# A change to a kernel

A Trainium2 kernel in raw Bass. Each change is traced through the code before it is run; then its result is given, and at the end why.

## The inputs

From the reference program:

~~~python
D_MODEL = 2048
BATCH = 1
SEQ = 512
DEPTH = 1
DEC_BATCH = 8
DEC_SEQ = 1
PAST_LEN = 2048
PAGE_SIZE = 128
ATTN_V_DIM = 128
ATTN_HEADS = (D_MODEL // 2) // ATTN_V_DIM
ATTN_QK_DIM = ATTN_V_DIM // 2
ATTN_WIDTH = ATTN_HEADS * ATTN_V_DIM
QK_WIDTH = ATTN_HEADS * 2 * ATTN_QK_DIM
SSM_WIDTH = D_MODEL - ATTN_WIDTH
SSM_CH = 16
SSM_GROUPS = SSM_WIDTH // SSM_CH
SSM_STATE = 64
MIX_WIDTH = ATTN_WIDTH + SSM_WIDTH
IN_WIDTH = 2 * QK_WIDTH + ATTN_WIDTH + SSM_WIDTH
DT_MIN = 1e-3
DT_MAX = 1e-1
PEER_HEADS = 8
PEER_TOPK = 16
PEER_NKEYS = 128
PEER_EXPERTS = PEER_NKEYS * PEER_NKEYS
PEER_QDIM = 256
PEER_HALF = PEER_QDIM // 2
PEER_BLOCK = 128
Q_BLOCK = 128
ROPE_THETA = 10000.0
EPS = 1e-6
NEG_INF = -1e30
kernel_name = 'hybrid_diffattn_s5_peer_decode_step'
~~~

The reference program's inputs, by name, type and shape:

~~~text
x_prompt: float32 [1, 512, 2048]
x_sample: float32 [8, 1, 2048]
cache_k: float32 [1, 160, 128, 8, 128]
cache_v: float32 [1, 160, 128, 8, 128]
state_ssm_re: float32 [1, 8, 64, 64]
state_ssm_im: float32 [1, 8, 64, 64]
page_table: int32 [8, 16]
g_mix: float32 [1, 2048]
w_in: float32 [1, 2048, 4096]
lambda_q1: float32 [1, 64]
lambda_k1: float32 [1, 64]
lambda_q2: float32 [1, 64]
lambda_k2: float32 [1, 64]
g_sub: float32 [1, 128]
ssm_a_re: float32 [1, 64, 64]
ssm_a_im: float32 [1, 64, 64]
ssm_log_dt: float32 [1, 64]
ssm_b_re: float32 [1, 64, 64, 16]
ssm_b_im: float32 [1, 64, 64, 16]
ssm_c_re: float32 [1, 64, 16, 64]
ssm_c_im: float32 [1, 64, 16, 64]
ssm_d: float32 [1, 64, 16]
w_glu: float32 [1, 1024, 1024]
b_glu: float32 [1, 1024]
w_out: float32 [1, 2048, 2048]
g_ffn: float32 [1, 2048]
peer_w_q: float32 [1, 2048, 2048]
peer_sub_keys: float32 [1, 8, 2, 128, 128]
peer_u: float32 [1, 16384, 2048]
peer_v: float32 [1, 16384, 2048]
g_final: float32 [2048]
~~~

## The kernel

This version passes the check below. Parts that the changes do not touch are left out, as marked.

~~~python
from contextlib import ExitStack
import math
import numpy as np
import concourse.bass as bass
from concourse import mybir
F32 = mybir.dt.float32
F32R = mybir.dt.float32r
I32 = mybir.dt.int32
U32 = mybir.dt.uint32
ALU = mybir.AluOpType
ACT = mybir.ActivationFunctionType
AX = mybir.AxisListType
ds = bass.ds
P = 128
D = 2048
KT = D // P
NS, NT = 8, 512
T = NS + NT
HALVES = ((0, 264), (264, 256))
H = 8
# ... lines 21 to 39 left out
SB = 8
KEEP = 4 * (2 * GP * CH + 2 * 9 * GP + 9 * GP + 2 * (SB + 1) * GP + (SB + 1) * GP + 4 * GP)
class Chain:
    def __init__(self, eng, sem):
        self.eng, self.sem, self.base, self.n = eng, sem, 0, 0
    def __call__(self, ins):
        self.n += 1
        ins.then_inc(self.sem, 1)
        self.eng.wait_ge(self.sem, self.base + self.n)
# ... lines 49 to 54 left out
def common(nc, ctx, ins, outs):
# ... lines 56 to 59 left out
    def at(name, shape, dt=F32, off=None):
        size = int(np.prod(shape[1:])) * 4
        size = (size + 31) // 32 * 32
        if off is None:
            off = m.top = (m.top + 31) // 32 * 32
            m.top += size
        assert off + size <= nc.sbuf_usable_end, (name, off, size, nc.sbuf_usable_end)
        t = nc.alloc_sbuf_tensor_at(name, shape, dt, offset=off)
        m.end = off + size
        return t
    m.at = at
    m.sem = lambda n: ctx.enter_context(nc.semaphore(n))
# ... lines 72 to 86 left out
    m.acc = ctx.enter_context(nc.psum_tensor("acc", [P, 2, 2, 512], F32))
    m.aux = ctx.enter_context(nc.psum_tensor("aux", [P, 4, 512], F32))
    m.raw_in = [m.sem(f"raw_in{s}") for s in range(2)]
    m.hi_done = m.sem("hi_done"); m.lo_done = m.sem("lo_done"); m.mm_done = m.sem("mm_done"); m.acc_free = m.sem("acc_free")
    m.x2_stored = m.sem("x2_stored")
    m.acts_stored = [m.sem(f"acts_stored{s}") for s in range(2)]
    m.first_acts_in, m.first_gates_in = m.sem("first_acts_in"), m.sem("first_gates_in")
    m.gelu_ready, m.gelu_hi, m.gelu_lo = m.sem("gelu_ready"), m.sem("gelu_hi"), m.sem("gelu_lo")
# ... lines 95 to 99 left out
def split_hi(m, act, u, s, pair, used=None):
    act.wait_ge(m.raw_in[s], pair * 16 + 16)
    act.wait_ge(*(used or (m.mm_done, u + 1)))
    act.activation(m.wh[s][:, :, :], m.raw[s][:, :, :], ACT.Copy).then_inc(m.hi_done, 1)
# ... lines 104 to 126 left out
        mm = pe.matmul(o, m.wl[s][:, k, :], rhs_hi[:, k, c0:c0 + n], start=False, stop=(k == k_range[-1]))
# ... lines 128 to 154 left out
def stage_a(nc, m, ins, outs):
    at, sem = m.at, m.sem
# ... lines 157 to 178 left out
    Z = {n: sem("z_" + n) for n in "params_in bc_in cc_in exps_ready exponents_ready angles_ready sines_ready powers_ready input_ready steps_ready e_made qq_made chain".split()}
    e_stored, qq_stored = [sem(f"z_e{j}") for j in range(2)], [sem(f"z_q{j}") for j in range(2)]
    sq = at("sq", [P, 4, T], F32, off=m.top - 4 * T * 4)
    g_in, t_in, c_in, x_in = sem("g_in"), sem("t_in"), sem("c_in"), [sem(f"x_in{j}") for j in range(4)]
    sq_ready, sq_used, hh_ready, hl_ready = sem("sq_ready"), sem("sq_used"), sem("hh_ready"), sem("hl_ready")
    sq_summed, total = sem("sq_summed"), tt[:, 3, :]
    rt_ready, tables, z_done, zero_done, q_ready = sem("rt_ready"), sem("tables"), sem("z_done"), sem("zero_done"), sem("q_ready")
    l_in, lam_sums, lam_exps, lam_done, pad_done = sem("l_in"), sem("lam_sums"), sem("lam_exps"), sem("lam_done"), sem("pad_done")
    st_z, kp_in, kp_used = [sem(f"st_z{j}") for j in range(4)], [sem(f"kp_in{j}") for j in range(RING)], sem("kp_used")
    keys = ins["cache_k"]
    with nc.Block() as block:
# ... lines 190 to 238 left out
        def _(act):
            act.wait_ge(g_in, 16)
            for k in range(KT):
                if k % 4 == 0:
                    act.wait_ge(x_in[k // 4], 16)
                act.activation(m.hh[:, k, :], m.xt[:, k, :], ACT.Copy, scale=m.gains[:, 0, k:k + 1]).then_inc(hh_ready, 1)
# ... lines 245 to 272 left out
            for t in range(N_IN):
# ... lines 274 to 276 left out
                if t == 0:
                    act.wait_ge(Z["params_in"], 48)
                    act.activation(f(3), f(2), ACT.Exp).then_inc(Z["exps_ready"], 1)
                if t == 1:
                    act.wait_ge(Z["exponents_ready"], 1)
                    act.activation(f(6), f(4), ACT.Exp).then_inc(Z["exps_ready"], 1)
# ... lines 283 to 349 left out
        def _(dve):
            def remainder(u):
                dve.wait_ge(m.hi_done, u + 1)
                dve.tensor_tensor(m.wl[u][:, :, :], m.raw[u][:, :, :], m.wh[u][:, :, :].bitcast(F32), ALU.subtract).then_inc(m.lo_done, 1)
            dve.wait_ge(g_in, 16)
            dve.wait_ge(m.lo_done, 2)
            for k in range(KT):
                dve.wait_ge(hh_ready, k + 1)
                dve.scalar_tensor_tensor(m.hl[:, k, :], m.xt[:, k, :], m.gains[:, 0, k:k + 1], m.hh[:, k, :].bitcast(F32), ALU.mult, ALU.subtract).then_inc(hl_ready, 1)
# ... lines 359 to 361 left out
            for k in range(KT):
# ... lines 363 to 365 left out
                else:
                    dve.wait_ge(sq_used, k)
                    dve.tensor_tensor(total, total, sq[:, k % 4, :], ALU.add).then_inc(sq_used, 1)
# ... lines 369 to 380 left out
            def rope(t, kept, between=None):
# ... lines 382 to 394 left out
                for x in range(2):
                    if r >= 1:
                        dve.wait_ge(st_z[x], 16 * r)
                    dve.tensor_tensor(zo[x][:, :], tt[:, 2 * x, :], tt[:, 2 * x + 1, :], ALU.add if x else ALU.subtract).then_inc(z_done, 1)
# ... lines 399 to 433 left out
            def exponents():
                dve.wait_ge(Z["params_in"], 48)
                dve.wait_ge(Z["exps_ready"], 1)
# ... lines 437 to 456 left out
            def all_powers():
                dve.wait_ge(Z["angles_ready"], 1)
                dve.wait_ge(Z["sines_ready"], 2)
                dve.wait_ge(Z["exps_ready"], 2)
# ... lines 461 to 466 left out
            def input_matrix():
# ... lines 468 to 480 left out
                cplx(dve, ch, bb[:, 1, :, :], fr[0], bc[:, 1, :, :], fr[1], bc[:, 0, :, :], tb, ALU.add).then_inc(Z["input_ready"], 1)
# ... lines 482 to 494 left out
            def input_steps(q):
# ... lines 496 to 498 left out
                cplx(dve, ch, eb[q % 2][:, 0, :, :, :], coeffs(bb[:, 0], g0, PPQ, CL), spread(pw[:, 0], g0, PPQ, CL), coeffs(bb[:, 1], g0, PPQ, CL), spread(pw[:, 1], g0, PPQ, CL),
                     tr2[:, :, :, :], ALU.subtract).then_inc(Z["e_made"], 1)
                dve.wait_ge(Z["e_made"], 2 * q + 1)
                cplx(dve, ch, eb[q % 2][:, 1, :, :, :], coeffs(bb[:, 0], g0, PPQ, CL), spread(pw[:, 1], g0, PPQ, CL), coeffs(bb[:, 1], g0, PPQ, CL), spread(pw[:, 0], g0, PPQ, CL),
                     tr2[:, :, :, :], ALU.add).then_inc(Z["e_made"], 1)
                dve.wait_ge(Z["e_made"], 2 * q + 2)
            def output_steps(k):
# ... lines 506 to 513 left out
                first, second = (pw[:, 0], pw[:, 1]) if r == 0 else (npw, pw[:, 0])
                cplx(dve, ch, qo[k % 2][:, :, :, :], coeffs(cc[:, 0], g0, ng, 9), spread(first, g0, ng, 9), coeffs(cc[:, 1], g0, ng, 9), spread(second, g0, ng, 9), qt[:, :, :, :], ALU.subtract).then_inc(Z["qq_made"], 1)
# ... lines 516 to 524 left out
            dve.tensor_reduce(m.lam[:, 0:2], lamp[:, :, :], AX.X, ALU.add).then_inc(lam_sums, 1)
# ... lines 526 to 532 left out
            dve.tensor_tensor(m.lam[:, 4:5], m.lam[:, 3:4], m.lam[:, 2:3], ALU.subtract).then_inc(lam_done, 1)
            dve.wait_ge(lam_done, 2)
            dve.tensor_scalar(m.lam[:, 4:5], m.lam[:, 4:5], -LAM0, None, ALU.add).then_inc(lam_done, 1)
# ... lines 536 to 560 left out
def stage_m(nc, m, ins, outs):
    at, sem = m.at, m.sem
# ... lines 563 to 594 left out
    S = {n: sem("m_" + n) for n in ("params_in bc_in state_in masks_in consts_in new_token_in ug_zero ug_in exps_ready exponents_ready sines_ready angles_ready powers_ready input_matrix_ready row_ready "
# ... lines 596 to 598 left out
    q_in = [sem(f"m_qin{j}") for j in range(2)]
    vp_in = [sem(f"m_vpin{j}") for j in range(VR)]
    ug_in, e_in, qq_in = ([sem(f"m_{n}{q}") for q in range(QP)] for n in ("ugin", "ein", "qqin"))
# ... lines 602 to 605 left out
    rows = lambda i, n: hv[:, i:i + SB * (n - 1) + 1:SB, :, :]
# ... lines 607 to 615 left out
    with nc.Block() as block:
# ... lines 617 to 702 left out
        def _(act):
            def load_head(h):
                for n, t in enumerate((m.qT, m.kT, m.vT)):
                    act.dma_start(qkv[:, h % 2, n, :], t[h, :, NS:T]).then_inc(q_in[h % 2], 16)
# ... lines 707 to 713 left out
            act.activation(stT[:, PAST:PAST + 1], m.acc[:, 1, 0, 0:1], ACT.Exp, bias=dsm[:, 1:2], scale=0.125).then_inc(S["softmax_exps"], 1)
            for slot, (h, step) in enumerate(slots):
                s = h % 2
                if step == 0:
# ... lines 718 to 720 left out
                    act.activation(vtok[:, s, :, :].rearrange("p a b -> p (a b)"), m.aux[:, 0, :], ACT.Copy).then_inc(S["turn_kept"], 1)
# ... lines 722 to 729 left out
                if 1 <= step <= 4:
# ... lines 731 to 734 left out
                    act.activation(wT[:, q % 2, 0:q + 1, :].rearrange("p a b -> p (a b)"), m.aux[:, 0, 0:128 * (q + 1)], ACT.Copy).then_inc(S["turn_kept"], 1)
                if step >= 2:
                    q, it = step - 2, 4 * h + step - 2
                    act.wait_ge(S["out_done"], it + 1)
                    act.activation(ot[:, h, NS + 128 * q:NS + 128 * q + 128], m.aux[:, 1, 0:128], ACT.Copy).then_inc(S["out_kept"], 1)
                if step == 4:
# ... lines 741 to 743 left out
                    act.activation(pvs[:, :], m.aux[:, 2, :], ACT.Copy).then_inc(S["sums_kept"], 1)
                if step == 5:
                    act.wait_ge(S["picked"], h + 1)
                    act.activation(ot[:, :, h], m.aux[:, 1, 256:256 + H], ACT.Copy).then_inc(S["pick_kept"], 1)
# ... lines 748 to 750 left out
                if slot in E_SLOT:
# ... lines 752 to 755 left out
                    for n in range(4):
# ... lines 757 to 761 left out
                        act.activation(dst[:, :, NC:NC + 1], src[:, :, NC - 1:NC], ACT.Copy).then_inc(S["ring_kept"], 1)
# ... lines 763 to 798 left out
                if slot in GELU_HI:
                    for tile in range(4 * GELU_HI[slot], 4 * GELU_HI[slot] + 4):
                        act.wait_ge(m.gelu_ready, tile + 1)
                        act.activation(gh[:, tile, :], yg[:, tile, :], ACT.Copy).then_inc(m.gelu_hi, 1)
# ... lines 803 to 805 left out
        def _(pe):
# ... lines 807 to 811 left out
            pe.matmul(m.acc[:, 1, 0, 0:1], qk2[:, :, :, :].rearrange("p a b n -> p (a b n)"), m.ones[:, 0:1], start=True, stop=True).then_inc(S["new_score"], 1)
            for slot, (h, step) in enumerate(slots):
# ... lines 814 to 816 left out
                if step < 4:
# ... lines 818 to 823 left out
                    mm.then_inc(S["scored"], 1)
# ... lines 825 to 936 left out
        def _(dve):
# ... lines 938 to 957 left out
            for slot, (h, step) in enumerate(slots):
                if step < 4:
                    q, it = step, 4 * h + step
                    dve.wait_ge(S["scored"], it + 1)
# ... lines 962 to 973 left out
                if slot == 0:
                    for j in range(2):
                        dve.wait_ge(S["weights_done"], j + 1)
                        dve.tensor_copy(wtk[:, 8 * j:8 * j + 8, :].rearrange("p j n -> p (j n)"), m.acc[:, 1, j, :]).then_inc(S["weights_kept"], 1)
# ... lines 978 to 1003 left out
                for j in FIX_SLOT.get(slot, ()):
                    dve.wait_ge(S["carried"], 1)
                    advance(dve, ch, rows(SB, SB - 1), rows(SB + j, SB - 1), j, SB - 1, w1, w2)
# ... lines 1007 to 1013 left out
                if slot - 1 in ROWS_SLOT:
                    q = ROWS_SLOT[slot - 1]
                    dve.wait_ge(S["ring_kept"], RING_ROWS[q] + 4)
                    dve.tensor_tensor(km[:, :, 0:CH], km[:, :, 0:CH], de[:, :, :], ALU.add).then_inc(S["first_added"], 1)
                if slot in GELU_LO:
                    for tile in range(2 * GELU_LO[slot], 2 * GELU_LO[slot] + 2):
                        dve.wait_ge(m.gelu_hi, tile + 1)
                        dve.tensor_tensor(gl[:, tile, :], yg[:, tile, :], gh[:, tile, :].bitcast(F32), ALU.subtract).then_inc(m.gelu_lo, 1)
                for u, part in GLU_REST.get(slot, ()):
                    k = slice(4 * part, 4 * part + 4)
                    dve.wait_ge(m.hi_done, u + 1)
                    x = dve.tensor_tensor(m.wl[u % 2][:, k, :], m.raw[u % 2][:, k, :], m.wh[u % 2][:, k, :].bitcast(F32), ALU.subtract)
# ... lines 1026 to 1028 left out
            ch(dve.tensor_tensor(ot[:, :, 0:NS], ot[:, :, 0:NS], nv[:, :, :], ALU.add))
# ... lines 1030 to 1032 left out
def stage_d(nc, m, ins, outs):
    at, sem = m.at, m.sem
# ... lines 1035 to 1037 left out
    sq = at("sq2", [P, 4, T]); stg = at("stg", [P, 2, 2, T]); rs = at("head_rs", [H, T]); bgl = at("bgl", [P, 8]); gsub = at("gsub", [P, 2])
# ... lines 1039 to 1041 left out
    S = {n: sem("d_" + n) for n in "const_in x_in row_ready head_squared head_summed head_root root_inverse head_spread head_scaled gain_ready heads_hi heads_lo glu_tile glu_kept sigmoid_ready mixed mixed_hi mixed_lo squares_ready squares_added residual_added".split()}
    with nc.Block() as block:
# ... lines 1044 to 1068 left out
        def _(act):
            act.wait_ge(S["const_in"], 32)
            for n in range(N_GLU):
                u = U_GLU + n
                for j, (t, hf) in enumerate(GLU_TILES):
# ... lines 1074 to 1077 left out
                    act.activation(stg[:, n % 2, t, c0:c0 + w], m.acc[:, t, hf, 0:w], ACT.Sigmoid, bias=bgl[:, 2 * n + t:2 * n + t + 1]).then_inc(S["glu_kept"], 1)
# ... lines 1079 to 1086 left out
                if n == N_GLU - 1:
                    for h in HEADS_SPLIT[n]:
                        act.wait_ge(S["head_scaled"], 2 * h + 2)
                        act.activation(m.hh[:, h, :], ot[:, h, :], ACT.Copy).then_inc(S["heads_hi"], 1)
                for t in range(2):
                    act.wait_ge(S["mixed"], 2 * n + t + 1)
                    act.activation(m.hh[:, 8 + 2 * n + t, :], yg[:, 2 * n + t, :], ACT.Copy).then_inc(S["mixed_hi"], 1)
                if n < N_GLU - 1:
                    for h in HEADS_SPLIT[n]:
                        act.wait_ge(S["head_scaled"], 2 * h + 2)
                        act.activation(m.hh[:, h, :], ot[:, h, :], ACT.Copy).then_inc(S["heads_hi"], 1)
# ... lines 1098 to 1105 left out
        def _(pe):
# ... lines 1107 to 1119 left out
            for n in range(N_GLU):
                u, s = U_GLU + n, n % 2
                pe.wait_ge(m.lo_done, u + 3)
                for j, (t, hf) in enumerate(GLU_TILES):
                    if n >= 1:
                        pe.wait_ge(S["glu_kept"], 4 * (n - 1) + j + 1)
                    (c0, w), o = HALVES[hf], m.acc[:, t, hf, 0:HALVES[hf][1]]
# ... lines 1127 to 1141 left out
            for k in range(KT):
                pe.wait_ge(S["heads_lo"] if k < 8 else S["mixed_lo"], k % 8 + 1)
                for hf, (c0, w) in enumerate(HALVES):
                    o = m.acc[:, 0, hf, 0:w]
# ... lines 1146 to 1157 left out
        def _(dve):
# ... lines 1159 to 1169 left out
            def mixed_low(j):
                dve.wait_ge(S["mixed_hi"], j + 1)
                dve.tensor_tensor(m.hl[:, 8 + j, :], yg[:, j, :], m.hh[:, 8 + j, :].bitcast(F32), ALU.subtract).then_inc(S["mixed_lo"], 1)
# ... lines 1173 to 1176 left out
            def head_low(h):
                dve.wait_ge(S["heads_hi"], h + 1)
                dve.tensor_tensor(m.hl[:, h, :], ot[:, h, :], m.hh[:, h, :].bitcast(F32), ALU.subtract).then_inc(S["heads_lo"], 1)
# ... lines 1180 to 1199 left out
            with dve.Fori(0, N_OUT // 2) as i:
                for s in range(2):
                    dve.wait_ge(m.mm_done, i * 2 + (U_OUT + s + 3))
                    for hf, (c0, n) in enumerate(HALVES):
                        x = m.xt[:, ds(i * 2 + s, 1), c0:c0 + n].rearrange("p a n -> p (a n)")
                        x = dve.tensor_tensor(x, x, m.acc[:, s, hf, 0:n], ALU.add)
                    x.then_inc(S["residual_added"], 1)
                    dve.wait_ge(S["residual_added"], i * 2 + (s + 1))
                    dve.sem_inc(m.acc_free, 1)
                    dve.wait_ge(S["squares_ready"], i * 2 + (s + 1))
                    dve.wait_ge(S["squares_added"], i * 2 + (s + 2))
                    dve.tensor_tensor(total, total, sq[:, s, :], ALU.add).then_inc(S["squares_added"], 1)
TK = 16
HK = H * TK
NA = P
ND = T - NA
DT, DW = 4, ND // 4
ROWS = (NA,) + (DW,) * DT
BW = 28
NB = ND // BW
BB = BW // 4
NEG = -3.0e38
GRP, NG = 4, 32
GW = 4
# ... lines 1224 to 1230 stand in the diff
    sc = at("sc", [P, 2, 1 + DT, 2, P]); vals = at("vals", [P, 1 + DT, H * 2, TK])
    wk = at("wk", [P, 1 + DT, 2, P]); cand = at("cand", [P, 1 + DT, TK * TK]); wc = at("wc", [P, 1 + DT, TK * TK])
    assert m.end <= m.x0 + KT * T * 4
    ug = [at(f"ug{j}", [P, D], F32, off=m.x0 + j * D * 4) for j in range(GW)]
# ... lines 1235 to 1240 stand in the diff
    act0 = at("act0", [P, HK]); g0 = at("g0", [P, HK]); p0 = at("p0", [P, 2, HK]); pf = at("pf", [P, HK])
    tpa = at("tpa", [P, HK], U32); sm = at("esm", [P, 1 + DT, 2, H])
    first = m.top
    idx = at("idx", [P, 1 + DT, H * 2, TK], U32); tv = at("tv", [P, 1 + DT, H, TK]); tp = at("tp", [P, 1 + DT, H, TK], U32)
    idf = at("idf", [P, H * 2, TK]); iota = at("iota", [P, P]); eq = at("eq", [P, HK // 2, TK]); rs = at("rs2", [P, T])
    m.first_acts = at("a40", [P, GRP, ND], off=first); m.first_gates = at("g40", [P, NB, GRP, BW], off=first + GRP * ND * 4)
    m.first_end = first + 2 * GRP * ND * 4
    assert m.first_end <= m.top
    ast = at("ast", [P, 2, ND]); gt = at("gt", [P, 3, ND])
    u0 = m.top
# ... lines 1251 to 1257 stand in the diff
    choice_of = {15 + 8 * j: j for j in range(DT)}
    piece_of = {(11, 16, 24)[j - 1] + (1, 2, 2)[j - 1] * part: (j, part) for j in range(1, DT) for part in range(4)}
    with nc.Block() as block:
        @block.sync
        def _(sp):
            sp.dma_start(keysT[:, :, :], ins["keys_t"][:, :, :]).then_inc(S["keys_in"], 16)
            sp.dma_start(iota[:, :], ins["iota"][:, :]).then_inc(S["iota_in"], 16)
            with sp.Fori(0, (N_PQ + N_EXP) // 2) as i:
                for s in range(2):
                    load_unit(m, sp, i * 2 + (U_PQ + s + 2), s)
            for s in range(2):
                sp.wait_ge(m.acts_stored[s], 16 * GRP // 2)
            sp.dma_start(m.first_acts[:, :, :], m.aD[0:GRP, :, :].rearrange("e p n -> p e n")).then_inc(m.first_acts_in, 16)
            sp.wait_ge(S["gates_stored"], 16 * NB)
            sp.dma_start(m.first_gates[:, :, :, :].rearrange("p b e n -> p b (e n)"), m.gD[:, :, 0:GRP, :].rearrange("b p e n -> p b (e n)")).then_inc(m.first_gates_in, 16)
        @block.gpsimd
        def _(pool):
            with pool.Fori(0, N_PQ // 2) as i:
                for s in range(2):
                    split_lo(m, pool, i * 2 + (U_PQ + s + 2), s)
            for e in range(N_EXP):
                u = U_EXP_U + e
                split_lo(m, pool, u + 2, u % 2)
                for k in range(gathers_by(e), gathers_by(e + 1)):
                    if k == 0:
                        pool.wait_ge(S["idx_ready"], 1)
                    if k >= GW:
                        pool.wait_ge(S["dotted"], k - GW + 1)
# ... lines 1286 to 1288 left out
        def _(act):
            for h, (c0, n) in enumerate(HALVES):
                act.activation(rs[:, c0:c0 + n], m.aux[:, h, 0:n], ACT.Sqrt, bias=m.eps[:, 0:1], scale=1.0 / D).then_inc(S["root_ready"], 1)
            def keep_tokens(g):
                act.wait_ge(S["tok_turned"], 4 * g + 4)
                act.activation(htok[:, 512 * g:512 * g + 512], m.aux[:, 2 + g % 2, :], ACT.Copy).then_inc(S["tok_kept"], 1)
            for k in range(KT):
                act.wait_ge(S["h_ready"], k + 1)
                act.activation(m.hh[:, k, :], m.xt[:, k, :], ACT.Copy).then_inc(S["h_hi"], 1)
# ... lines 1298 to 1300 left out
            def keep_scores(i):
                for s in range(2):
                    act.wait_ge(S["scored"], 2 * i + s + 1)
                    if i >= 2:
                        act.wait_ge(S["head_taken"], i - 1)
                    act.activation(sc[0:DW, i % 2, 1:1 + DT, s, :], m.aux[0:DW, 2 * s, :].rearrange("p (t n) -> p t n", t=DT), ACT.Copy)
                    act.activation(sc[:, i % 2, 0, s, :], m.aux[:, 2 * s + 1, 0:P], ACT.Copy).then_inc(S["scores_kept"], 1)
            act.wait_ge(m.x2_stored, 16 * KT)
            for j in range(N_PQ):
# ... lines 1310 to 1312 left out
                if j >= 2:
                    act.wait_ge(S["scored"], j - 1)
                else:
                    act.wait_ge(S["h_lo"], KT)
                    act.wait_ge(S["tok_turned"], KT)
                for hf, (c0, w) in enumerate(HALVES):
                    x = act.activation(stg[:, j % 2, c0:c0 + w], m.acc[:, j % 2, hf, 0:w], ACT.Copy)
                x.then_inc(S["query_ready"], 1)
                act.wait_ge(S["query_ready"], j + 1)
# ... lines 1322 to 1325 left out
            for e in range(N_EXP):
                u, s = U_EXP_U + e, e % 2
                split_hi(m, act, u + 2, s, (u + 2) // 2, (m.mm_done, u + 3))
                if e >= 2:
                    act.wait_ge(st[s], 16 * (e // 2))
                act.activation(ast[:, s, :], m.acc[:, s, 0, 0:ND], ACT.Gelu_apprx_tanh).then_inc(m.acc_free, 1)
                act.wait_ge(m.acc_free, u + 3)
                act.dma_start(m.aD[e, :, :], ast[:, s, :]).then_inc(st[s], 16)
                if e == 0:
                    keep_scores(H - 1)
                    act.wait_ge(S["scores_kept"], 2 * H)
                    act.wait_ge(S["tok_kept"], 4)
                    act.wait_ge(S["iota_in"], 16)
                    act.activation(m.acc[:, 1, 1, 0:P], iota[:, :], ACT.Copy).then_inc(S["iota_placed"], 1)
                    for g in range(4):
                        act.activation(m.aux[:, g, :], htok[:, 512 * g:512 * g + 512], ACT.Copy).then_inc(S["h_placed"], 1)
                if e == 5:
                    act.wait_ge(S["best_shifted"], 1 + DT)
                    act.activation(tv[:, 0, :, :], tv[:, 0, :, :], ACT.Exp).then_inc(S["exps_ready"], 1)
                    act.activation(tv[0:DW, 1:1 + DT, :, :], tv[0:DW, 1:1 + DT, :, :], ACT.Exp).then_inc(S["exps_ready"], 1)
# ... lines 1346 to 1351 stand in the diff
                    b = batch_of[e]
                    blk, n = b // BB, b % BB
                    act.wait_ge(S["spread_done"], b + 1)
                    if n == 0:
                        if blk >= 2:
# ... lines 1357 to 1364 stand in the diff
            act.wait_ge(S["dotted"], HK)
            act.activation(act0[:, :], act0[:, :], ACT.Gelu_apprx_tanh).then_inc(S["dots_gelu"], 1)
            act.wait_ge(S["gates_stored"], 16 * NB)
        @block.tensor
        def _(pe):
            def first_queries():
                pe.wait_ge(m.lo_done, U_PQ + 4)
                pe.wait_ge(m.acc_free, U_PQ + 2)
                for k in range(KT):
                    pe.wait_ge(S["h_hi"], k + 1)
                    if k % 4 == 0 and k >= 8:
                        pe.wait_ge(S["tok_kept"], k // 4 - 1)
                    pe.transpose(m.aux[:, 2 + (k // 4) % 2, P * (k % 4):P * (k % 4) + P], m.xt[:, k, 0:NA], m.ident[:, :]).then_inc(S["tok_turned"], 1)
                    for j in range(2):
                        for h, (c0, n) in enumerate(HALVES):
                            o = m.acc[:, j, h, 0:n]
                            pe.matmul(o, m.wh[j][:, k, :], m.hh[:, k, c0:c0 + n], start=(k == 0), stop=False)
                            pe.matmul(o, m.wl[j][:, k, :], m.hh[:, k, c0:c0 + n], start=False, stop=False)
                for j in range(2):
                    for k in range(KT):
                        pe.wait_ge(S["h_lo"], k + 1)
                        for h, (c0, n) in enumerate(HALVES):
                            mm = pe.matmul(m.acc[:, j, h, 0:n], m.wh[j][:, k, :], m.hl[:, k, c0:c0 + n], start=False, stop=(k == KT - 1))
                    mm.then_inc(m.mm_done, 1)
            def scores(i, first=False):
                for s in range(2):
                    pe.wait_ge(S["query_ready"], i * 2 + (s + 1))
                    if not first:
                        pe.wait_ge(S["scores_kept"], i * 2 + (s - 1))
                    key = keysT[:, ds(i * 2 + s, 1), :].rearrange("p a n -> p (a n)")
                    pe.matmul(m.aux[:, 2 * s + 1, 0:P], stg[:, s, 0:NA], key, start=True, stop=True)
                    for t in range(DT):
                        mm = pe.matmul(m.aux[0:DW, 2 * s, P * t:P * t + P], stg[:, s, NA + DW * t:NA + DW * t + DW], key, start=True, stop=True)
                    mm.then_inc(S["scored"], 1)
            def dense(e, s):
                u = e + U_EXP_U
                pe.wait_ge(m.lo_done, u + 3)
                pe.wait_ge(m.acc_free, u + 1)
                o = m.acc[:, s, 0, 0:ND]
                for k in range(KT):
                    pe.matmul(o, m.wh[s][:, k, :], m.hh[:, k, NA:T], start=(k == 0), stop=False)
                    pe.matmul(o, m.wh[s][:, k, :], m.hl[:, k, NA:T], start=False, stop=False)
                    mm = pe.matmul(o, m.wl[s][:, k, :], m.hh[:, k, NA:T], start=False, stop=(k == KT - 1))
                mm.then_inc(m.mm_done, 1)
            def turn_choice(j, ready, side):
                pe.wait_ge(S["choice_ready"], ready)
                if side is not None:
                    pe.wait_ge(S["side_kept"], side)
                for x in range(3):
                    mm = pe.transpose(m.acc[:, 0, 1, DW * x:DW * x + DW], gx[0:DW, j * 3 + x, 0:P], m.ident[0:DW, 0:DW])
                mm.then_inc(S["choice_turned"], 1)
# ... lines 1416 to 1424 stand in the diff
            pe.wait_ge(S["tok_kept"], 4)
            unit_matmuls(m, pe, U_PQ + 2, 0, m.hh, m.hl, 0)
            scores(0, True)
            unit_matmuls(m, pe, U_PQ + 3, 1, m.hh, m.hl, 1)
            with pe.Fori(0, H - 2) as i:
                unit_matmuls(m, pe, i * 2 + (U_PQ + 4), 0, m.hh, m.hl, 0)
                scores(i + 1)
                unit_matmuls(m, pe, i * 2 + (U_PQ + 5), 1, m.hh, m.hl, 1)
            dense(0, 0)
            scores(H - 1)
            dense(1, 1)
            with pe.Fori(0, 7) as i:
                for s in range(2):
                    dense(i * 2 + (s + 2), s)
            turn_choice(0, 1, None)
            for i in range(3):
                for n in range(8):
                    dense(i * 8 + (16 + n), n % 2)
                    if n < BB:
                        spread(n, i * BB + n, i * 8 + (n + 1))
                turn_choice(i + 1, i + 2, i * 8 + 8)
            with pe.Fori(0, NB - 3) as i:
                for n in range(8):
                    dense(i * 8 + (40 + n), n % 2)
                    if n < BB:
                        spread(n, i * BB + (3 * BB + n), i * BB + (25 + n))
        @block.vector
        def _(dve):
            count = [0]
            def done(ins):
                count[0] += 1
                ins.then_inc(S["chain"], 1)
                return count[0]
            def after(n):
                dve.wait_ge(S["chain"], n)
            def ch(ins):
                after(done(ins))
            dve.wait_ge(S["root_ready"], 2)
            ch(dve.reciprocal(rs[:, :], rs[:, :]))
            dve.wait_ge(m.x2_stored, 16 * KT)
            for k in range(KT):
                dve.scalar_tensor_tensor(m.xt[:, k, :], m.xt[:, k, :], m.gains[:, 1, k:k + 1], rs[:, :], ALU.mult, ALU.mult).then_inc(S["h_ready"], 1)
            for k in range(KT):
                dve.wait_ge(S["h_hi"], k + 1)
                dve.tensor_tensor(m.hl[:, k, :], m.xt[:, k, :], m.hh[:, k, :].bitcast(F32), ALU.subtract).then_inc(S["h_lo"], 1)
            def choose(h):
                dve.wait_ge(S["scores_kept"], 2 * h + 2)
# ... lines 1472 to 1489 left out
                pairs = [done(dve.tensor_tensor(cand[0:n, t, :].rearrange("p (a b) -> p a b", a=TK),
                                                vals[0:n, t, 2 * h, :].unsqueeze(2).broadcast_to([n, TK, TK]),
                                                vals[0:n, t, 2 * h + 1, :].unsqueeze(1).broadcast_to([n, TK, TK]), ALU.add)) for t, n in tiles]
# ... lines 1493 to 1509 left out
                dve.sem_inc(S["head_taken"], 1)
            def find_keys(t, out, part):
# ... lines 1512 to 1522 left out
                half = slice(HK // 2 * g, HK // 2 * (g + 1))
                ch(dve.tensor_tensor(eq[0:n, :, :], pf[0:n, half].unsqueeze(2).broadcast_to([n, HK // 2, TK]), iota[0:n, 0:TK].unsqueeze(1).broadcast_to([n, HK // 2, TK]), ALU.is_equal))
                e4 = eq[0:n, :, :].rearrange("p (h k) j -> p h k j", h=H // 2)
                ch(dve.tensor_tensor(e4, e4, il[:, 4 * g:4 * g + 4, c, :].unsqueeze(2).broadcast_to([n, H // 2, TK, TK]), ALU.mult))
                ch(dve.tensor_reduce(out(c)[:, half], eq[0:n, :, :], AX.X, ALU.add))
            def shift(t):
                n = ROWS[t]
                ch(dve.tensor_copy(sm[0:n, t, 0, :], tv[0:n, t, :, 0]))
                dve.tensor_tensor(tv[0:n, t, :, :], tv[0:n, t, :, :], sm[0:n, t, 0, :].unsqueeze(2).broadcast_to([n, H, TK]), ALU.subtract).then_inc(S["best_shifted"], 1)
            def weigh(t, out):
                n = ROWS[t]
                ch(dve.tensor_reduce(sm[0:n, t, 0, :], tv[0:n, t, :, :], AX.X, ALU.add))
                ch(dve.reciprocal(sm[0:n, t, 1, :], sm[0:n, t, 0, :]))
                ch(dve.tensor_tensor(out.rearrange("p (h k) -> p h k", h=H), tv[0:n, t, :, :], sm[0:n, t, 1, :].unsqueeze(2).broadcast_to([n, H, TK]), ALU.mult))
            def offer_choice(j, part):
                if part == 0:
                    weigh(1 + j, gx[0:DW, 3 * j, 0:P])
                find_keys(1 + j, lambda c: gx[0:DW, 3 * j + 1 + c, 0:P], part)
                if part == 3:
                    dve.sem_inc(S["choice_ready"], 1)
            def dot(k):
                if k == 0:
                    dve.wait_ge(S["h_placed"], 4)
                dve.wait_ge(ug_in[k % GW], 16 * (k // GW) + 16)
                dve.scalar_tensor_tensor(ug[k % GW][:, :], ug[k % GW][:, :], 1.0, m.aux[:, :, :].rearrange("p a n -> p (a n)"), ALU.mult, ALU.mult,
                                         accum_out=act0[:, k:k + 1]).then_inc(S["dotted"], 1)
            def one_hots(b):
                n = b % BB
                if b == 0:
                    dve.wait_ge(S["iota_placed"], 1)
                if n == 0 and b > 0:
                    dve.wait_ge(S["spread_done"], b)
                elif b >= 2:
                    dve.wait_ge(S["spread_done"], b - 1)
# ... lines 1557 to 1565 stand in the diff
                find_keys(0, lambda c: p0[:, c, :], part)
            ch(dve.scalar_tensor_tensor(pf[:, :], p0[:, 0, :], float(P), p0[:, 1, :], ALU.mult, ALU.add))
            dve.tensor_copy(m.idx0[:, :], pf[:, :]).then_inc(S["idx_ready"], 1)
# ... lines 1569 to 1592 stand in the diff
            dve.wait_ge(S["dots_gelu"], 1)
            ch(dve.tensor_tensor(m.w0[:, :], act0[:, :], g0[:, :], ALU.mult))
def sums_by(j):
    return min(HK, max(0, (j - 2) * 14 // 13))
def rows_by(j):
    return min(HK, j * 14 // 13)
def stage_f(nc, m, ins, outs):
    at, sem = m.at, m.sem
    m.top = m.x0 + KT * T * 4
    a4 = [m.first_acts, at("a41", [P, GRP, ND])]
    g4 = [m.first_gates, at("g41", [P, NB, GRP, BW])]
    vh = [at(f"vh{s}", [P, GRP, ND], F32R) for s in range(2)]
    vl = [at(f"vl{s}", [P, GRP, ND], F32R) for s in range(2)]
    y_sb = at("y_sb", [P, D])
    assert m.end <= m.x0 + 3 * KT * T * 4
    m.top = m.first_end
    sq = at("sq3", [P, 4, T]); rs = at("rs3", [P, T])
    vg = [at(f"vg{j}", [P, D]) for j in range(GW)]
    y_tok = m.aux[:, :, :].rearrange("p a n -> p (a n)")
    S = {n: sem("g_" + n) for n in "ain1 gin1 weighed first_weighed weighed_hi first_hi weighed_lo first_lo sum_added tile_done rows_added y_kept y_turned squares_ready squares_added squares_summed root_ready out_ready out_stored".split()}
    ain, gin, x_in = [m.first_acts_in, S["ain1"]], [m.first_gates_in, S["gin1"]], [sem(f"g_x_in{n}") for n in range(4)]
    vg_in = [sem(f"g_vgin{j}") for j in range(GW)]
    with nc.Block() as block:
        def turn_loads(sp, i, last):
            for gg in range(2):
                g = i * 2 + gg
                for n in range(4):
                    if last and gg == 1 and n >= 2:
                        continue
                    load_unit(m, sp, i * 8 + (U_EXP_V + 4 * gg + n + 2), n % 2)
                    if n == 1 and not (last and gg == 1):
# ... lines 1624 to 1654 left out
        def _(act):
            def w_hi(g, s):
                act.wait_ge(S["weighed"], g + 1)
                act.wait_ge(S["tile_done"], g * 16 - 15)
                act.activation(vh[s][:, :, :], a4[s][:, :, :], ACT.Copy).then_inc(S["weighed_hi"], 1)
            for e in range(GRP):
                act.wait_ge(S["first_weighed"], e + 1)
                act.activation(vh[0][:, e, :], a4[0][:, e, :], ACT.Copy).then_inc(S["first_hi"], 1)
# ... lines 1663 to 1671 left out
            def turn(i, last):
                for gg in range(2):
                    for n in range(4):
                        if not (last and gg == 1 and n >= 2):
                            split_hi(m, act, i * 8 + (U_EXP_V + 4 * gg + n + 2), n % 2, i * 4 + (U_EXP_V // 2 + 2 * gg + n // 2 + 1),
                                     (S["tile_done"], i * 32 + (16 * gg + 4 * n + 4)))
                        if n == 1 and not (last and gg == 1):
                            w_hi(i * 2 + (gg + 1), 1 - gg)
                        if last and gg == 0 and n == 2:
                            act.wait_ge(S["rows_added"], HK)
                            for g in range(4):
                                x = act.activation(y_sb[:, 512 * g:512 * g + 512], m.aux[:, g, :], ACT.Copy)
                            x.then_inc(S["y_kept"], 1)
                        if last and gg == 1 and n >= 1:
# ... lines 1686 to 1693 left out
            for h, (c0, n) in enumerate(HALVES):
                act.activation(rs[:, c0:c0 + n], m.aux[:, h, 0:n], ACT.Sqrt, bias=m.eps[:, 0:1], scale=1.0 / D).then_inc(S["root_ready"], 1)
        @block.tensor
        def _(pe):
            def turn(i, last):
                for gg in range(2):
                    g = i * 2 + gg
                    pe.wait_ge(S["weighed_lo"], g + 1)
                    for n in range(4):
# ... lines 1703 to 1705 left out
                        for d in range(4):
                            r = i * 32 + (16 * gg + 4 * n + d)
                            pe.wait_ge(S["sum_added"], r + 1)
                            o = m.acc[:, d // 2, d % 2, 0:ND]
# ... lines 1710 to 1714 left out
                        if last and gg == 0 and n == 3:
# ... lines 1716 to 1728 left out
        def _(dve):
            dve.sem_inc(S["sum_added"], 4)
            def weigh(g):
# ... lines 1732 to 1734 left out
                a = a4[s][:, :, :].rearrange("p e (b n) -> p e b n", b=NB)
                dve.tensor_tensor(a, a, g4[s][:, :, :, :].rearrange("p b e n -> p e b n"), ALU.mult).then_inc(S["weighed"], 1)
            def low(g):
                s = g % 2
                dve.wait_ge(S["weighed_hi"], g + 1)
                dve.tensor_tensor(vl[s][:, :, :], a4[s][:, :, :], vh[s][:, :, :].bitcast(F32), ALU.subtract).then_inc(S["weighed_lo"], 1)
            def add_row(k):
# ... lines 1742 to 1744 left out
                else:
                    dve.wait_ge(S["rows_added"], k)
                    dve.scalar_tensor_tensor(y_tok, vg[k % GW][:, :], m.w0[:, k:k + 1], y_tok, ALU.mult, ALU.add).then_inc(S["rows_added"], 1)
            def add_square(k):
# ... lines 1749 to 1751 left out
                else:
                    dve.wait_ge(S["squares_added"], k)
                    dve.tensor_tensor(rs[:, :], rs[:, :], sq[:, k % 4, :], ALU.add).then_inc(S["squares_added"], 1)
            dve.wait_ge(ain[0], 16)
            dve.wait_ge(gin[0], 16)
            for e in range(GRP):
                a = a4[0][:, e, :].rearrange("p (b n) -> p b n", b=NB)
# ... lines 1759 to 1761 left out
            for e in range(GRP):
                dve.wait_ge(S["first_hi"], e + 1)
                dve.tensor_tensor(vl[0][:, e, :], a4[0][:, e, :], vh[0][:, e, :].bitcast(F32), ALU.subtract).then_inc(S["first_lo"], 1)
            dve.wait_ge(S["first_lo"], GRP)
            dve.sem_inc(S["weighed_lo"], 1)
            for g in range(NG):
                for n in range(4):
# ... lines 1769 to 1771 left out
                    if j == N_EXP - 4:
                        for q in range(4):
                            dve.wait_ge(S["y_turned"], q + 1)
                            x = m.xt[:, 4 * q:4 * q + 4, 0:NA]
                            dve.tensor_tensor(x, x, m.aux[:, q, :].rearrange("p (a n) -> p a n", a=4), ALU.add)
                    for d in range(4):
                        r = 4 * j + d
                        dve.wait_ge(S["tile_done"], r + 1)
                        x = m.xt[:, 4 * n + d, NA:T]
                        dve.tensor_tensor(x, x, m.acc[:, d // 2, d % 2, 0:ND], ALU.add).then_inc(S["sum_added"], 1)
# ... lines 1782 to 1791 left out
            dve.wait_ge(S["root_ready"], 2)
# ... lines 1793 to 1797 left out
def program(nc, ins, outs):
    with ExitStack() as ctx:
        m = common(nc, ctx, ins, outs)
        dram = lambda n, s: nc.dram_tensor(n, s, F32).ap()
        m.qT = dram("q_rows", [8, P, T])
# ... lines 1803 to 1806 left out
        m.x2 = dram("x_mid", [P, KT, T])
        m.aD = dram("expert_acts", [P, P, ND])
        m.gD = dram("expert_gates", [NB, P, P, BW])
        for stage in (stage_a, stage_m, stage_d, stage_e, stage_f):
# ... lines 1811 to 1814 left out
            m.sem = new
# ... lines 1816 to 1824 left out
def _cols(a):
    return a.reshape(-1, P).T
def _constants():
    c = {"ident": np.eye(P), "ones": np.ones((P, P)), "eps": np.full((P, 1), EPS), "iota": np.tile(np.arange(P), (P, 1))}
# ... lines 1829 to 1832 left out
    pos = np.concatenate([np.full(NS, PAST), np.arange(NT)]).astype(f)
# ... lines 1834 to 1840 left out
_OUTS = {"k_t": (8, P, T), "v_t": (8, P, T), "ssm_prompt": (P, 2, GP), "ssm_sample": (P, NS, 2, GP), "y_t": (P, KT, T)}
# ... lines 1842 to 1882 left out
~~~

## The check

Each version is built for the chip and then run in the instruction-level simulator with its race detector on. The run must end, and the outputs must be finite and agree with the reference within bounds. A version can fail by a data race, a semaphore race, a deadlock, NaN or inf, wrong values, a read of memory that it has not written, or a refusal by the build. The simulator fills memory that was never written with NaN and refuses most reads of bytes that still belong to an earlier tile.

## Change 1, to the kernel above

~~~diff
--- before.py
+++ after.py
@@ -1224,7 +1224,7 @@
 def gathers_by(e):
     return min(HK, max(0, (e - 8) * 11 // 10))
 def dots_by(e):
-    return min(HK, max(0, (e - 11) * 11 // 10))
+    return min(HK, max(0, (e - 12) * 11 // 10))
 def stage_e(nc, m, ins, outs):
     at, sem = m.at, m.sem
     m.top = m.x0
@@ -1235,6 +1235,8 @@
     hx = m.x0 + KT * T * 4
     gx = at("gx", [P, KT, T], F32, off=hx)
     keyrow = at("keyrow", [P, KT, T], F32, off=hx + KT * T * 4)
+    keyr, gxr = at("keyr", [P, KT, T], F32R, off=hx + KT * T * 4), at("gxr", [P, KT, T], F32R, off=hx)
+    pair_rows = lambda n, t: (gxr, 10 + 2 * t) if n % 2 and t else (keyr, 14 if n % 2 else 8 + 2 * t)
     m.top = m.free
     m.idx0 = at("idx0", [P, HK], I32); m.w0 = at("w0", [P, HK])
     m.kept = m.top
@@ -1251,7 +1253,8 @@
     stg = at("stg2", [P, 2, T]); htok = at("htok", [P, D]); keysT = at("keysT", [P, 16, P])
     m.top = u0
     gs = [at(f"gs{j}", [P, P, BW]) for j in range(2)]
-    S = {n: sem("e_" + n) for n in "keys_in iota_in root_ready h_ready h_hi h_lo tok_turned tok_kept query_ready scored scores_kept head_taken chain idx_ready h_placed iota_placed best_shifted exps_ready choice_ready choice_turned keys_ready spread_done side_kept dotted dots_gelu gates_stored".split()}
+    gth = at("gth", [P, ND], F32R); last = at("last", [P, 2, P])
+    S = {n: sem("e_" + n) for n in "keys_in iota_in root_ready h_ready h_hi h_lo tok_turned tok_kept query_ready scored scores_kept head_taken chain idx_ready h_placed iota_placed best_shifted exps_ready choice_ready choice_turned keys_ready spread_done side_kept highs_kept dotted dots_gelu gates_stored".split()}
     st = m.acts_stored
     ug_in = [sem(f"e_ugin{j}") for j in range(GW)]
     batch_of = {8 * (b // BB) + 16 + b % BB: b for b in range(NB * BB)}
@@ -1346,6 +1349,7 @@
                 if e in choice_of:
                     j = choice_of[e]
                     act.wait_ge(S["choice_turned"], j + 1)
+                    act.activation(gth[:, DW * j:DW * j + DW], m.acc[:, 0, 1, 0:DW], ACT.Copy)
                     act.activation(gt[:, :, DW * j:DW * j + DW], m.acc[:, 0, 1, 0:3 * DW].rearrange("p (x n) -> p x n", x=3), ACT.Copy).then_inc(S["side_kept"], 1)
                     side += 1
                 if e in batch_of:
@@ -1357,8 +1361,12 @@
                             act.wait_ge(S["gates_stored"], 16 * (blk - 1))
                         if blk == 0:
                             act.wait_ge(S["h_placed"], 4)
-                    act.activation(gs[blk % 2][:, :, 4 * n:4 * n + 4].rearrange("p e t -> p t e"), m.acc[:, 0, 1, :].rearrange("p (t e) -> p t e", t=4), ACT.Copy).then_inc(S["side_kept"], 1)
+                    g = gs[blk % 2]
+                    act.activation(g[:, :, 4 * n:4 * n + 2].rearrange("p e t -> p t e"), m.acc[:, 0, 1, :].rearrange("p (t x e) -> p t x e", t=2, x=2)[:, :, 0, :], ACT.Copy)
+                    act.activation(g[:, :, 4 * n + 2:4 * n + 4].rearrange("p e t -> p t e"), m.acc[:, 1, 1, :].rearrange("p (t e) -> p t e", t=4)[:, 1:4:2, :], ACT.Copy).then_inc(S["highs_kept"], 1)
                     side += 1
+                if e - 1 in batch_of:
+                    blk, n = batch_of[e - 1] // BB, batch_of[e - 1] % BB
                     if n == BB - 1:
                         act.wait_ge(S["side_kept"], side)
                         act.dma_start(m.gD[blk, :, :, :].rearrange("p e n -> p (e n)"), gs[blk % 2][:, :, :].rearrange("p e n -> p (e n)")).then_inc(S["gates_stored"], 16)
@@ -1416,9 +1424,11 @@
             def spread(n, b, side):
                 pe.wait_ge(S["keys_ready"], b + 1)
                 pe.wait_ge(S["side_kept"], side)
-                for t in range(4):
-                    r = 4 * (n % 2) + t
-                    mm = pe.matmul(m.acc[:, 0, 1, P * t:P * t + P], keyrow[:, r, 0:P], keyrow[:, 8 + r, 0:P], start=True, stop=True)
+                for t in range(3):
+                    rows, r = pair_rows(n, t)
+                    o = m.acc[:, 0, 1, 2 * P * t:2 * P * t + 2 * P] if t < 2 else m.acc[:, 1, 1, P:3 * P]
+                    pe.matmul(o.rearrange("p (x e) -> p x e", x=2), keyr[:, 4 * (n % 2) + t, 0:P], rows[:, r:r + 2, 0:P], start=True, stop=True)
+                mm = pe.matmul(m.acc[:, 1, 1, 3 * P:4 * P], keyrow[:, 4 * (n % 2) + 3, 0:P], last[:, n % 2, :], start=True, stop=True)
                 mm.then_inc(S["spread_done"], 1)
             first_queries()
             pe.wait_ge(S["keys_in"], 16)
@@ -1557,9 +1567,29 @@
                 line = m.acc[:, 1, 1, 0:P]
                 for t in range(4):
                     c, r = 4 * b + t, 4 * (n % 2) + t
-                    dve.tensor_scalar(keyrow[:, r, 0:P], line, gt[:, 2, c:c + 1], None, ALU.is_equal)
-                    x = dve.tensor_scalar(keyrow[:, 8 + r, 0:P], line, gt[:, 1, c:c + 1], gt[:, 0, c:c + 1], ALU.is_equal, ALU.mult)
+                    second = gt[:, 1, c:c + 1]
+                    if t < 3:
+                        rows, q = pair_rows(n, t)
+                        dve.tensor_scalar(keyr[:, r, 0:P], line, gt[:, 2, c:c + 1], None, ALU.is_equal)
+                        dve.tensor_scalar(rows[:, q, 0:P], line, second, gth[:, c:c + 1].bitcast(F32), ALU.is_equal, ALU.mult)
+                        dve.tensor_scalar(rows[:, q + 1, 0:P], line, second, gt[:, 0, c:c + 1], ALU.is_equal, ALU.mult)
+                    else:
+                        dve.tensor_scalar(keyrow[:, r, 0:P], line, gt[:, 2, c:c + 1], None, ALU.is_equal)
+                        x = dve.tensor_scalar(last[:, n % 2, :], line, second, gt[:, 0, c:c + 1], ALU.is_equal, ALU.mult)
                 x.then_inc(S["keys_ready"], 1)
+            def keep_gates(b):
+                g, n = gs[b // BB % 2], b % BB
+                dve.wait_ge(S["highs_kept"], b + 1)
+                two = g[:, :, 4 * n:4 * n + 2].rearrange("p e t -> p t e")
+                dve.tensor_tensor(two, two, m.acc[:, 0, 1, :].rearrange("p (t x e) -> p t x e", t=2, x=2)[:, :, 1, :], ALU.add)
+                one = g[:, :, 4 * n + 2]
+                dve.tensor_tensor(one, one, m.acc[:, 1, 1, 2 * P:3 * P], ALU.add).then_inc(S["side_kept"], 1)
+            def rest_of_gates(j):
+                c, odd = DW * j, j % 2
+                full = lambda x: x[:, c + 2 * odd:c + 2 * odd + DW - 2].rearrange("p (b t) -> p b t", t=4)[:, :, 0:3]
+                edge = slice(c, c + 1) if odd else slice(c + DW - 2, c + DW)
+                ch(dve.tensor_tensor(full(gt[:, 0, :]), full(gt[:, 0, :]), full(gth[:, :].bitcast(F32)), ALU.subtract))
+                ch(dve.tensor_tensor(gt[:, 0, edge], gt[:, 0, edge], gth[:, edge].bitcast(F32), ALU.subtract))
             for h in range(H):
                 choose(h)
             for part in range(4):
@@ -1569,24 +1599,31 @@
             dve.wait_ge(S["idx_ready"], 1)
             for t in range(1 + DT):
                 shift(t)
-            k = 0
+            k = kept = 0
             for e in range(N_EXP):
                 if e == 5:
                     dve.wait_ge(S["exps_ready"], 2)
                     weigh(0, g0[:, :])
                     for part in range(4):
                         offer_choice(0, part)
-                while k < dots_by(e):
-                    dot(k)
-                    k += 1
+                while kept < sum(1 for x in batch_of if x < e - (e in batch_of)):
+                    keep_gates(kept)
+                    kept += 1
                 if e in batch_of:
                     b = batch_of[e]
                     if (4 * b + 3) // DW != (4 * b - 1) // DW:
                         j = (4 * b + 3) // DW
                         dve.wait_ge(S["side_kept"], 8 * j + 1)
+                        rest_of_gates(j)
                     one_hots(b)
+                while k < dots_by(e):
+                    dot(k)
+                    k += 1
                 if e in piece_of:
                     offer_choice(*piece_of[e])
+            while kept < NB * BB:
+                keep_gates(kept)
+                kept += 1
             while k < HK:
                 dot(k)
                 k += 1
~~~

### Trace

**Step 1. The diff in order.**
- `dots_by` starts one expert later (12, not 11).
- `keyr` and `gxr` are F32R names over the bytes of `keyrow` and `gx`. `pair_rows` picks rows in them.
- `gth` [P,392] F32R and `last` [P,2,128] are new, after `gs`. Semaphore `highs_kept` is new.
- ACT, choice: an extra copy to `gth` before the `gt` copy.
- ACT, batch: two copies, from bank acc[0,1] and bank acc[1,1], with an increment of `highs_kept`. The gates DMA moves to the next expert.
- PE `spread`: three F32R matmuls of 256 columns and one F32 matmul of 128. Outputs are acc[0,1] and acc[1,1] columns P:4P.
- DVE: `one_hots` is rewritten. `keep_gates` (increments `side_kept`) and `rest_of_gates` are new. Dots move after `one_hots`.

**Step 2. Constants.** T=520, ND=392, DW=98, NB=14, BB=7. Batch b sits at expert 8(b//7)+16+b%7: b=0 at 16, b=6 at 22, b=7 at 24, b=97 at 126. Reading N_EXP as 128, expert 127 exists for the delayed last DMA.

**Step 3. Do the pair rows overlap anything?** Even n: `keyr` rows 8-9, 10-11, 12-13. Odd n: `keyr` 14-15, then `gxr` 12-13 and 14-15. Stationary rows are 0-3 and 4-7. Choices use `gx` rows 3j to 3j+2, at most 11. No row is shared, and only columns 0:P are touched, while `dense` reads `m.hh[:, k, NA:T]`. Both operands of each of the first three matmuls are written through F32R names. The fourth uses `keyrow` and `last`, both F32. A 256-column output at 0 or 256 of acc[0,1], or at 128 of acc[1,1], stays within one bank.

**Step 4. Are the high and low parts right?** Column c=4b+t needs the subtraction only for t<3. For j even, 98j is a multiple of 4: 24 blocks of four take t=0..2, and the edge c+96, c+97 is t=0,1. For j odd, 98j leaves 2: the edge is only c (t=2), c+1 (t=3) stays whole, and the blocks start at c+2. Batch 24 spans 96..99; `rest_of_gates(0)` has covered 96 and 97, and `rest_of_gates(1)` covers 98 before `one_hots(24)`. ACT keeps x=0 of both pairs in acc[0,1], and `[1:4:2]` takes P:2P (high of t=2) and 3P:4P (whole t=3). DVE adds x=1 and 2P:3P. The sums are correct.

**Step 5. Can `side_kept` be met by the wrong increment?** ACT's choice 0 makes 1. `keep_gates(0..6)` makes 2..8. `turn_choice(1, 2, 8)` waits for 8 before ACT can make 9. `spread` of b=7 waits for 9, so DVE's next increment is 10. In the last loop b=21 waits for 25 = 4 choices + 21 batches. Each value therefore has one maker. The last DMA waits for 4+98=102, which also covers `keep_gates(97)`. No semaphore race appears here.

**Step 6. DVE loop order.** At e=18 the bound is x<17, so `keep_gates(0)` precedes `one_hots(2)`. At e=22 kept reaches 5, then `one_hots(6)`. At e=23 `keep_gates(5)` and `(6)` run. At e=26 `keep_gates(7)` precedes `one_hots(9)`. At e=127 the count is 98.

**Step 7. Does this deadlock with the later dots?** Pool at iteration e needs dotted ≥ floor(1.1(e-7))-4. Pool has already split unit e+2, so PE can reach `dense(e+2)`. DVE at e+2 has floor(1.1(e-10)) dots, which is enough. Its `keep_gates` there needs batches no later than expert e+1. At the start, Pool e=12 needs one dot and DVE has two after e=14, before it waits at 16 for choice 0. No cycle follows from the printed lines.

**Step 8. Who orders reuse of acc[0,1] and the one-hot rows?** `spread` waits `side_kept`, after both readers. The rows are guarded by `dve.wait_ge(S["spread_done"], b - 1)`, or b when n is 0. The `gth` copy precedes the incrementing `gt` copy on ACT's FIFO. `gs` receives ACT's write before DVE through `highs_kept`.

**Step 9. Bank acc[1,1].** Formerly, after ACT placed the iota, only DVE read this bank. Now PE writes `m.acc[:, 1, 1, P:3 * P]` and `3 * P:4 * P`, while `line = m.acc[:, 1, 1, 0:P]` is still read by DVE. Bytes are disjoint; the matmuls' start clears bits, not data, so `line` keeps its values. But is a DVE read ordered against a PE write of the same bank? Take b=2, expert 18. `spread` waits keys_ready ≥ 3 and side_kept ≥ 3, the latter made by `keep_gates(1)`. On DVE at e=19 the sequence is `keep_gates(1)`, then `one_hots(3)`, which waits only spread_done ≥ 2, that is spreads 0 and 1. So `keep_gates(1)` releases `spread(2)` and DVE goes straight to twelve instruction forms, eleven of them reading `line` (corrected in step 10). Nothing makes `one_hots(3)` wait for `spread(2)` or the reverse. The same holds in the middle (b=50, `one_hots(51)`).

**Step 10. Correction and a second overlap.** Per batch there are three instructions for each of t=0..2 and two for t=3: eleven, all reading `line`. After `spread(2)`, ACT reads columns P and 3P of acc[1,1] while `one_hots(3)` may still be reading `line`. The Trainium skill's PSUM page says two engines on one bank and quadrant at once collide even at disjoint columns, reads against reads included. All 128 partitions are used, so quadrants do not separate them.

**Step 11. Space.** The additions are 1568+1024=2592 bytes above `gs`. From `first`, stage E now ends at 17952+3136+4704+28672+2592=57056. Stage F ends at 12544+8320+2080+32768=55712 from the same point. The new top is 1344 bytes above anything stage F proves to fit. `m.free` is left out, so the full total cannot be formed; a refusal is possible but not shown.

**Step 12. Forecast.** Values, counts and waits hold. The shown fault is the unordered sharing of PSUM bank acc[1,1] between PE writes and DVE reads of `line`, with ACT reads as a second pair. It recurs through most batches. The remaining doubt is whether the detector reports accesses to disjoint columns of a bank, and the smaller one is space. The likely first failure is a PSUM bank conflict.

Verdict before the run: it fails with a data race (chance of passing: 38 in 100).

### Result

The version failed with a data race.

~~~text
PsumBankConflict: PSUM bank conflict (core 0): DVE READ(acc) and the earlier PE WRITE(acc) both use PSUM bank 3, partitions 0-31, and nothing orders them: the earlier instruction is PE instruction #8957 and engine DVE is only synchronized with PE instructions through #8905.
Prior Instruction I-17215 :  PE Matmult out=[dt.float32@acc_set+1920:[[2048, 128], [1, 128]]] in=[dt.float32@last_13486_set:[[256, 128], [1, 128]], dt.float32@keyrow_13458_set+1560:[[8320, 128], [1, 128]]] start_tensor_calc=True stop_tensor_calc=True tile_size=(128, 128) tile_position=(0, 0)  update:S[e_spread_done]++1
Current Instruction I-20298 : DVE TensorScalarPtr wait:S[e_chain]>=718 out=[dt.float32r@keyr_13459_set+2080:[[8320, 128], [1, 128]]] in=[dt.float32@acc_set+1536:[[2048, 128], [1, 128]], dt.float32@gt_13479_set+788:[[1176, 128], [1, 1]]] op0=AluOpType.is_equal reverse0=False op1=AluOpType.bypass reverse1=False apply_transpose=False is_tensor_scalar_addr=False is_scalar_tensor_tensor=False is_tensor_tensor_scan=False negate_second_output=False 
~~~

## Trying a fix

Step 9's fault, at its earliest pair: `acc_set+1920` is column 3P of `spread(0)`'s `last` matmul, and `acc_set+1536` is `line` in `one_hots(1)` (`gt` +788 is column 4). Reading `iota` from SBUF removes `line` from bank 3, curing step 10's pair too.

~~~diff
--- before.py
+++ after.py
@@ -1565,5 +1565,5 @@
                 elif b >= 2:
                     dve.wait_ge(S["spread_done"], b - 1)
-                line = m.acc[:, 1, 1, 0:P]
+                line = iota[:, :]
                 for t in range(4):
                     c, r = 4 * b + t, 4 * (n % 2) + t
~~~

DVE's remaining reads of bank 3 are in `keep_gates`, between `highs_kept` and the `side_kept` that releases the next `spread`. The `iota_placed` wait still covers the load of `iota`. `m.first_gates` overlays `iota`, but its load waits for every `gates_stored`, hence for the last `one_hots`. No space or count changes, and the failing version got past the build. Later batches ran in no check yet, so a hidden deadlock or wrong value remains possible. Chance of passing: 85 in 100.

The patched version passed the check.

The run confirms that reading `iota` from SBUF removes the conflict and that later batches hold no fault the check sees; it was not a run on a chip. The patch cures the fault, adds no wait, and keeps the whole change, giving up only the constant's place in PSUM. In the printed lines, ACT's copy into `m.acc[:, 1, 1, 0:P]` now serves only `iota_placed`. Taking it out and moving DVE's wait to `iota_in` is a further edit that was not run.

## Why change 1 failed

The deciding rule is stated by the Trainium skill's PSUM page: different engines that access one bank and quadrant at the same time collide even at disjoint columns. Before the change, PE wrote nothing in acc[1,1] during the batches, and `iota_placed` ordered ACT's write before the reads. That page reports an error and mostly wrong reader data, so a run on a chip would be expected to go wrong when the accesses overlap in time; this version was not run on a chip.

The trace in hindsight. The forecast was right. Step 9 decided it with `spread(2)` against `one_hots(3)`; the reported pair is earlier, where no `spread_done` wait exists at all: for b=1 neither guard in `one_hots` applies. Step 9's "twelve instruction forms" is false: 3·3+2 = 11, as step 10 corrects.

The result settles the doubt over disjoint columns and, since the build reached simulation, the space doubt of step 11. Step 10's second overlap, ACT reads of acc[1,1] beside DVE reads of `line`, is not in the message, and the patched version no longer contains it. Step 2 read `N_EXP` as 128, and step 11 could not see `m.free`; neither carries the finding.

To carry over. When a change brings a second engine to a PSUM bank, as when matmul outputs move into spare columns beside a constant that another engine keeps reading, check by bank and quadrant that waits order each pair of accesses by different engines, reads against reads included. Start with the first trips, where guards such as `b >= 2` are skipped, and then check that the guards of later trips name the right batch.
